# Gated short-convolution block followed by three-pattern windowed attention with gated output

A Trainium2 kernel in Tile, and a series of changes to it. Each change is traced through the code, then its result is given.

The first phase projects the normalised input through `conv_w_in`, applies a three-tap gated convolution, projects back with `conv_w_out` and adds the residual; fp32 products are built from F32R high and low parts in three matmuls. The attention phase queues the projections as `items` of costed thunks. It interleaves them through `fill` with the `A`, `B`, `C` and `D` steps of 24 units, each a pair of heads `hp` and a pattern `g`. PE runs that phase in code order under `tc.manual_schedule`, while ACT, DVE, GpSimd and the DMA queues are ordered by tracked dependencies and tile slots. Scores go through a softmax with a subtracted maximum, and for `g == 2` the three patterns are merged, gated and projected with `wo1` and `wo2`.

## The inputs

The reference program's inputs, by name, type and shape:

~~~text
x: float32 [1, 1024, 1024]
conv_norm: float32 [1, 1024]
conv_w_in: float32 [1, 1024, 8192]
conv_w: float32 [1, 3, 2048]
conv_w_out: float32 [1, 2048, 1024]
attn_norm: float32 [1, 1024]
attn_w_in: float32 [1, 1024, 10240]
attn_q_gain: float32 [1, 3, 64]
attn_k_gain: float32 [1, 3, 64]
attn_w_out: float32 [1, 1024, 1024]
rel_bias: float32 [32, 48]
~~~

## The kernel

This version passes the check below.

~~~python
import math
from contextlib import ExitStack
import numpy as np
import concourse.bass as bass
import concourse.tile as tile
from concourse import mybir
from concourse._compat import with_exitstack
F32 = mybir.dt.float32
F32R = mybir.dt.float32r
I32 = mybir.dt.int32
AF = mybir.ActivationFunctionType
OP = mybir.AluOpType
AX = mybir.AxisListType
PSUM = bass.MemoryType.PSUM
DRAM = bass.MemoryType.DRAM
P = 128
D = 1024
S = 1024
KT = D // P
HALF = 512
E = 2048
NE = E // P
H = 16
HP = H // 2
G = 3
EPS = 1e-6
NEG = -1.0e30
@with_exitstack
def trunk(ctx: ExitStack, tc: tile.TileContext, a, out):
    nc = tc.nc
    consts = ctx.enter_context(tc.tile_pool(name="consts", bufs=1))
    dram = ctx.enter_context(tc.tile_pool(name="dram", bufs=1, space=DRAM))
    bigp = ctx.enter_context(tc.tile_pool(name="bigp", bufs=1))
    wp = ctx.enter_context(tc.tile_pool(name="wp", bufs=4))
    def const(name, shape):
        t = consts.tile(shape, F32, name=name)
        nc.gpsimd.dma_start(t, a[name])
        return t
    def load_w(src, n=1024):
        lo = wp.tile([P, 1024], F32R, name="wlo", tag="wlo", bufs=3)[:, :n]
        hi = wp.tile([P, 1024], F32R, name="whi", tag="whi", bufs=3)[:, :n]
        raw = wp.tile([P, 1024], F32, name="wraw", tag="wraw", bufs=2)[:, :n]
        nc.sync.dma_start(raw, src)
        nc.scalar.activation(hi, raw, AF.Copy)
        nc.vector.tensor_tensor(lo, raw, hi.bitcast(F32), op=OP.subtract)
        return hi, lo
    def rsqrt(pool, src, n, name, y=None):
        if y is None:
            y = pool.tile([P, n], F32, name=name, tag=name)
        t = pool.tile([P, n], F32, name=name + "t", tag=name + "t")
        nc.vector.tensor_scalar(y.bitcast(I32), src.bitcast(I32), -0.5, 1597463007.0, op0=OP.mult, op1=OP.add)
        for _ in range(3):
            nc.vector.tensor_tensor(t, y, y, op=OP.mult)
            nc.vector.scalar_tensor_tensor(t, t, -0.5, src, op0=OP.mult, op1=OP.mult)
            nc.vector.scalar_tensor_tensor(y, t, 1.5, y, op0=OP.add, op1=OP.mult)
        return y
    g1 = const("conv_norm", [P, KT])
    ident = const("ident", [P, P])
    ones = consts.tile([P, 1], F32, name="ones")
    nc.gpsimd.memset(ones, 1.0)
    ms2 = consts.tile([P, 24], F32, name="ms2")
    sqacc = consts.tile([P, S], F32, name="sqacc")
    def mean_square(pool, acc, ps, n, view):
        for j in range(n):
            nc.tensor.matmul(ps[:, j:j + 1], view(acc, j), ones, start=True, stop=True)
    bigs = ExitStack()
    big = bigs.enter_context(tc.tile_pool(name="big", bufs=1))
    h = big.tile([P, KT, 2, S], F32R, name="h", tag="big")
    y32 = bigp.tile([P, NE, S], F32, name="y32", tag="big")
    x1d = dram.tile([KT, P, S], F32, name="x1d")
    vecd = dram.tile([G, H, 512], F32, name="vecd")
    sk0 = dram.tile([H, P * 385], F32, name="sk0")
    sk1 = dram.tile([H, P * 385], F32, name="sk1")
    sk2 = dram.tile([H, P * 257], F32, name="sk2")
    szd = dram.tile([HP, P, S], F32, name="szd")
    yd = dram.tile([HP, P, S], F32, name="yd")
    od = dram.tile([HP, S, 2, 132], F32, name="od")
    with tc.tile_pool(name="rp", bufs=1) as rp, tc.tile_pool(name="cps", bufs=7, space=PSUM) as cps, \
            tc.tile_pool(name="cst", bufs=1, space=PSUM) as cst:
        R = rp.tile([P, S], F32, name="R")
        R2 = rp.tile([P, S], F32, name="R2")
        def load_x(hf):
            cs = slice(hf * HALF, hf * HALF + HALF)
            for kt in range(KT):
                xt = y32[:, 8 + kt, cs]
                nc.sync.dma_start(xt, a["x"][hf, kt])
                hi, lo = h[:, kt, 0, cs], h[:, kt, 1, cs]
                nc.scalar.activation(hi, xt, AF.Copy, scale=g1[:, kt:kt + 1])
                nc.vector.scalar_tensor_tensor(lo, xt, g1[:, kt:kt + 1], hi.bitcast(F32), op0=OP.mult,
                                               op1=OP.subtract)
        def squares(hf):
            cs = slice(hf * HALF, hf * HALF + HALF)
            nc.scalar.activation(sqacc[:, cs], y32[:, 8, cs], AF.Square)
            for kt in range(1, KT):
                sq = y32[:, kt, cs]
                nc.scalar.activation(sq, y32[:, 8 + kt, cs], AF.Square)
                nc.gpsimd.tensor_tensor(sqacc[:, cs], sqacc[:, cs], sq, op=OP.add)
        def row_stats(hf):
            cs = slice(hf * HALF, hf * HALF + HALF)
            ps = cst.tile([P, HALF], F32, name="st", tag="st")
            mean_square(cp, sqacc, ps, 4, lambda t, j: t[:, hf * HALF + j * P:hf * HALF + (j + 1) * P])
            ms = cp.tile([P, 4], F32, name="ms", tag="ms")
            nc.vector.tensor_scalar(ms, ps[:, :4], 1.0 / D, EPS, op0=OP.mult, op1=OP.add)
            rt = rsqrt(cp, ms, 4, "rt")
            pb = cst.tile([P, HALF], F32, name="st", tag="st")
            for j in range(4):
                nc.tensor.transpose(pb[:, j * P:(j + 1) * P], rt[:, j:j + 1].to_broadcast([P, P]), ident)
            nc.scalar.activation(R[:, cs], pb, AF.Copy)
            nc.scalar.activation(R2[:, cs], R[:, cs], AF.Square)
        cw = const("conv_w", [P, NE, 3])
        g2 = const("attn_norm", [P, KT])
        def tables(vp, v):
            if v == 0:
                nc.gpsimd.dma_start(rel[:32], a["rel_bias"])
                nc.gpsimd.memset(rel[32:33], NEG)
            oh = vp.tile([33, 512], F32, name="oh", tag="oh", bufs=1)
            nc.gpsimd.dma_start(oh, a["onehot"][v])
            pv = cst.tile([P, HALF], F32, name="st", tag="st")
            nc.tensor.matmul(pv[:H], rel[:, v * H:(v + 1) * H], oh, start=True, stop=True)
            vs = vp.tile([H, 512], F32, name="vs", tag="vs", bufs=1)
            nc.scalar.activation(vs, pv[:H], AF.Copy)
            nc.gpsimd.dma_start(vecd[v], vs)
        def skew(v, h0):
            sk, w = ((sk0, 384), (sk1, 384), (sk2, 256))[v]
            nc.gpsimd.dma_start(sk[h0:h0 + 4].rearrange("h (i m) -> i h m", m=w + 1)[:, :, :w],
                                vecd[v, h0:h0 + 4][None, :, :w].to_broadcast([P, 4, w]))
        with tc.tile_pool(name="cp", bufs=2) as cp:
            rel = cp.tile([33, G * H], F32, name="rel", tag="rel", bufs=1)
            for e in range(NE):
                if e == 1:
                    for v in range(G):
                        tables(cp, v)
                elif 2 <= e < 14:
                    skew((e - 2) // 4, 4 * ((e - 2) % 4))
                vb = cp.tile([P, 2 + S], F32, name="vb", tag="vb")
                nc.gpsimd.memset(vb[:, 0:2], 0.0)
                us, sz, pB = {}, {}, {}
                W = {}
                def unit(k, hf):
                    evac(k, hf, products(k, hf))
                def products(k, hf):
                    cs = slice(hf * HALF, hf * HALF + HALF)
                    if k not in W:
                        W[k] = load_w(a["conv_w_in"][e, k])
                    whi, wlo = W[k]
                    ps = cps.tile([P, HALF], F32, name="pp", tag="pp")
                    for kt in range(KT):
                        ws = slice(kt * P, kt * P + P)
                        nc.tensor.matmul(ps, whi[:, ws], h[:, kt, 0, cs], start=(kt == 0), stop=False)
                        nc.tensor.matmul(ps, whi[:, ws], h[:, kt, 1, cs], start=False, stop=False)
                        nc.tensor.matmul(ps, wlo[:, ws], h[:, kt, 0, cs], start=False, stop=(kt == KT - 1))
                    return ps
                def evac(k, hf, ps):
                    cs = slice(hf * HALF, hf * HALF + HALF)
                    if k == 0:
                        us[hf] = cp.tile([P, HALF], F32, name="us", tag="us")
                        nc.vector.tensor_tensor(us[hf], ps, R2[:, cs], op=OP.mult)
                    elif k == 1:
                        nc.vector.tensor_tensor(vb[:, 2 + hf * HALF:2 + hf * HALF + HALF], ps, us[hf], op=OP.mult)
                    elif k == 2:
                        zs = cp.tile([P, HALF], F32, name="zs", tag="zs")
                        nc.vector.tensor_tensor(zs, ps, R[:, cs], op=OP.mult)
                        sz[hf] = cp.tile([P, HALF], F32, name="sz", tag="sz")
                        nc.scalar.activation(sz[hf], zs, AF.Silu)
                        nc.gpsimd.tensor_tensor(sz[hf], sz[hf], R[:, cs], op=OP.mult)
                    else:
                        t = cp.tile([P, HALF], F32, name="t", tag="t")
                        o = hf * HALF
                        nc.scalar.activation(t, vb[:, o:o + HALF], AF.Copy, scale=cw[:, e, 0:1])
                        nc.vector.scalar_tensor_tensor(t, vb[:, o + 1:o + 1 + HALF], cw[:, e, 1:2], t, op0=OP.mult,
                                                       op1=OP.add)
                        nc.vector.scalar_tensor_tensor(t, vb[:, o + 2:o + 2 + HALF], cw[:, e, 2:3], t, op0=OP.mult,
                                                       op1=OP.add)
                        nc.vector.tensor_tensor(t, ps, t, op=OP.mult)
                        nc.gpsimd.tensor_tensor(y32[:, e, cs], t, sz[hf], op=OP.mult)
                if e == 0:
                    W[0] = load_w(a["conv_w_in"][0, 0])
                    for hf in range(2):
                        load_x(hf)
                        ps = {k: products(k, hf) for k in range(3)}
                        squares(hf)
                        row_stats(hf)
                        for k in range(3):
                            evac(k, hf, ps[k])
                    unit(3, 0)
                    unit(3, 1)
                else:
                    for k in range(4):
                        for hf in range(2):
                            unit(k, hf)
    yhl = big.tile([P, NE, 2, HALF], F32R, name="yhl", tag="big")
    with tc.tile_pool(name="ops", bufs=7, space=PSUM) as ops, tc.tile_pool(name="op", bufs=3) as op, \
            tc.tile_pool(name="x1p", bufs=10) as x1p:
        x1t = {}
        h1 = None
        def split(hf):
            cs = slice(hf * HALF, hf * HALF + HALF)
            for kt in range(NE):
                hi, lo = yhl[:, kt, 0], yhl[:, kt, 1]
                nc.scalar.activation(hi, y32[:, kt, cs], AF.Copy)
                nc.vector.tensor_tensor(lo, y32[:, kt, cs], hi.bitcast(F32), op=OP.subtract)
        def make_h1(hf, dt):
            cs = slice(hf * HALF, hf * HALF + HALF)
            hi, lo = h1[:, dt, 0, cs], h1[:, dt, 1, cs]
            nc.scalar.activation(hi, x1t[hf, dt], AF.Copy, scale=g2[:, dt:dt + 1])
            nc.vector.scalar_tensor_tensor(lo, x1t[hf, dt], g2[:, dt:dt + 1], hi.bitcast(F32), op0=OP.mult,
                                           op1=OP.subtract)
        for hf in range(2):
            cs = slice(hf * HALF, hf * HALF + HALF)
            split(hf)
            if hf == 1:
                h1 = bigp.tile([P, KT, 2, S], F32R, name="h1", tag="big")
                for dt in range(KT):
                    make_h1(0, dt)
            for dt in range(KT):
                xt = op.tile([P, HALF], F32, name="xr", tag="xr")
                nc.gpsimd.dma_start(xt, a["x"][hf, dt])
                ps = ops.tile([P, HALF], F32, name="pp", tag="pp")
                for c in range(2):
                    whi, wlo = load_w(a["conv_w_out"][dt, c])
                    for k8 in range(8):
                        kt = c * 8 + k8
                        ws = slice(k8 * P, k8 * P + P)
                        nc.tensor.matmul(ps, whi[:, ws], yhl[:, kt, 0], start=(kt == 0), stop=False)
                        nc.tensor.matmul(ps, whi[:, ws], yhl[:, kt, 1], start=False, stop=False)
                        nc.tensor.matmul(ps, wlo[:, ws], yhl[:, kt, 0], start=False, stop=(kt == NE - 1))
                x1 = x1p.tile([P, HALF], F32, name="x1", tag="x1")
                x1t[hf, dt] = x1
                nc.vector.tensor_tensor(x1, ps, xt, op=OP.add)
                nc.gpsimd.dma_start(x1d[dt, :, cs], x1)
                if dt == 0:
                    nc.scalar.activation(sqacc[:, cs], x1, AF.Square)
                else:
                    sq = op.tile([P, HALF], F32, name="sq", tag="sq", bufs=2)
                    nc.scalar.activation(sq, x1, AF.Square)
                    nc.gpsimd.tensor_tensor(sqacc[:, cs], sqacc[:, cs], sq, op=OP.add)
                if hf == 1:
                    make_h1(1, dt)
    bigs.close()
    swap = const("swap", [P, P])
    gain = const("gain", [P, G, 2])
    rtok = consts.tile([P, 24], F32, name="rtok")
    er2 = consts.tile([P, 32], F32, name="er2")
    with tc.tile_pool(name="pp", bufs=3, space=PSUM) as pp, tc.tile_pool(name="sp", bufs=2, space=PSUM) as sp, \
            tc.tile_pool(name="ptp", bufs=1, space=PSUM) as ptp, tc.tile_pool(name="opp", bufs=2, space=PSUM) as opp, \
            tc.tile_pool(name="ap", bufs=2) as ap, tc.tile_pool(name="sm", bufs=2) as sm, \
            tc.manual_schedule(engines={mybir.EngineType.PE}):
        def temp(shape):
            t = ap.tile(shape, F32, name="tmp", tag="tmp", bufs=4)
            return t
        def raw_tile():
            t = ap.tile([P, HALF], F32, name="raw", tag="raw", bufs=4)
            return t
        def qk_tile(dt):
            t = ap.tile([P, S], dt, name="qk", tag="qk", bufs=10)
            return t
        R1 = sqacc
        def stats():
            ps = pp.tile([P, HALF], F32, name="pp", tag="pp")
            for g in range(G):
                mean_square(sm, sqacc, ps[:, 8 * g:], 8, lambda t, j: blk(t, g, j))
            nc.vector.tensor_scalar(ms2, ps[:, :24], 1.0 / D, EPS, op0=OP.mult, op1=OP.add)
            rsqrt(sm, ms2, 24, "rt", rtok)
        def spread():
            for hf in range(2):
                pb = pp.tile([P, HALF], F32, name="pp", tag="pp")
                for j in range(4):
                    b = hf * 4 + j
                    nc.tensor.transpose(pb[:, j * P:(j + 1) * P], rtok[:, b:b + 1].to_broadcast([P, P]), ident)
                nc.scalar.activation(R1[:, hf * HALF:(hf + 1) * HALF], pb, AF.Copy)
                pb2 = pp.tile([P, HALF], F32, name="pp", tag="pp")
                for j in range(4):
                    b = hf * 4 + j
                    nc.tensor.transpose(pb2[:, j * P:(j + 1) * P], ms2[:, b:b + 1].to_broadcast([P, P]), ident)
                mt = temp([P, HALF])
                nc.vector.transpose(mt.rearrange("p (c q) -> p c q", q=32), pb2.rearrange("p (c q) -> p c q", q=32))
                nc.vector.tensor_scalar(er2[:, hf * 16:(hf + 1) * 16],
                                        mt.rearrange("p (c q) -> p c q", q=32)[:, :, 0], 8.0 * EPS, None, op0=OP.mult)
        def blk(t, g, b):
            if g == 0:
                return t[:, b * P:(b + 1) * P]
            if g == 1:
                return t.rearrange("p (n s c) -> p c n s", n=2, c=4)[:, b // 2, b % 2]
            return t.rearrange("p (i r) -> p r i", r=8)[:, b]
        items = []
        marks = {}
        y2 = {}
        def item(load=None):
            it = {"load": load, "thunks": [], "w": None}
            items.append(it)
            return it
        def project(it, load, hfs, done):
            it = item(load) if it is None else it
            def kt_step(hf, kt):
                cs = slice(hf * HALF, hf * HALF + HALF)
                whi, wlo = it["w"]
                if kt == 0:
                    it["ps"] = pp.tile([P, HALF], F32, name="pp", tag="pp")
                ps = it["ps"]
                ws = slice(kt * P, kt * P + P)
                nc.tensor.matmul(ps, whi[:, ws], h1[:, kt, 0, cs], start=(kt == 0), stop=False)
                nc.tensor.matmul(ps, whi[:, ws], h1[:, kt, 1, cs], start=False, stop=False)
                nc.tensor.matmul(ps, wlo[:, ws], h1[:, kt, 0, cs], start=False, stop=(kt == KT - 1))
                if kt == KT - 1:
                    done(hf, ps)
            for hf in hfs:
                for kt in range(KT):
                    it["thunks"].append((0.645, lambda hf=hf, kt=kt: kt_step(hf, kt)))
        def proj_z(hp):
            def done(hf, ps):
                cs = slice(hf * HALF, hf * HALF + HALF)
                zs = temp([P, HALF])
                nc.vector.tensor_tensor(zs, ps, R1[:, cs], op=OP.mult)
                nc.scalar.activation(zs, zs, AF.Silu)
                nc.gpsimd.dma_start(szd[hp, :, cs], zs)
            project(None, lambda: load_w(a["wz"][hp]), (0, 1), done)
        QK = {}
        def proj_qk(hp, g):
            u = {}
            def done(which):
                def f(hf, ps):
                    if "st" not in u:
                        u["st"] = sm.tile([P, 2, 32], F32, name="st", tag="st")
                    raw = raw_tile()
                    u[which, hf] = raw
                    nc.scalar.activation(raw, ps, AF.Copy, scale=gain[:, g, which:which + 1])
                    sq = temp([P, HALF])
                    nc.scalar.activation(sq, ps, AF.Square)
                    nc.vector.tensor_reduce(out=u["st"][:, which, hf * 16:(hf + 1) * 16],
                                            in_=sq.rearrange("p (c q) -> p c q", q=32), op=OP.add, axis=AX.X,
                                            apply_transpose=True)
                return f
            for which in range(2):
                project(None, lambda which=which: load_w(a["wqk"][hp, g, which]), (0, 1), done(which))
            def norm():
                pst = pp.tile([P, HALF], F32, name="pp", tag="pp")
                nc.tensor.matmul(pst[:, :64], swap, u["st"].rearrange("p w c -> p (w c)"), start=True, stop=True)
                ag = sm.tile([P, 2, 32], F32, name="ag", tag="ag")
                nc.vector.scalar_tensor_tensor(ag, pst[:, :64].rearrange("p (w c) -> p w c", w=2), 8.0 / 64,
                                               er2[:, None, :].to_broadcast([P, 2, 32]), op0=OP.mult, op1=OP.add)
                u["ri"] = rsqrt(sm, ag.rearrange("p w c -> p (w c)"), 64, "ri")
                QK[hp, g] = [qk_tile(F32) for _ in range(2)] if g == 2 else [qk_tile(F32R) for _ in range(5)]
            def scale(which, hf):
                lo, up = slice(0, 64), slice(64, 128)
                t = QK[hp, g]
                cs = slice(hf * HALF, hf * HALF + HALF)
                raw = u[which, hf]
                rb = temp([P, HALF])
                nc.vector.transpose(rb.rearrange("p (c q) -> p c q", q=32),
                                    u["ri"][:, which * 32 + hf * 16:which * 32 + (hf + 1) * 16, None]
                                    .to_broadcast([P, 16, 32]))
                if g == 2:
                    nc.gpsimd.tensor_tensor(t[which][:, cs], raw, rb, op=OP.mult)
                    return
                q0, q1, ql, k0, k1 = t
                q0f, q1f, k0f, k1f = (x.bitcast(F32) for x in (q0, q1, k0, k1))
                nc.vector.tensor_tensor(raw, raw, rb, op=OP.mult)
                if which == 0:
                    nc.scalar.activation(q0[lo, cs], raw[lo], AF.Copy)
                    nc.scalar.activation(q0[up, cs], raw[lo], AF.Copy)
                    nc.scalar.activation(q1[lo, cs], raw[up], AF.Copy)
                    nc.scalar.activation(q1[up, cs], raw[up], AF.Copy)
                    nc.vector.tensor_tensor(ql[lo, cs], raw[lo], q0f[lo, cs], op=OP.subtract)
                    nc.vector.tensor_tensor(ql[up, cs], raw[up], q1f[up, cs], op=OP.subtract)
                else:
                    nc.scalar.activation(k0[lo, cs], raw[lo], AF.Copy)
                    nc.scalar.activation(k1[up, cs], raw[up], AF.Copy)
                    nc.vector.tensor_tensor(k0[up, cs], raw[lo], k0f[lo, cs], op=OP.subtract)
                    nc.vector.tensor_tensor(k1[lo, cs], raw[up], k1f[up, cs], op=OP.subtract)
            return [norm] + [lambda w=w, hf=hf: scale(w, hf) for hf in range(2) for w in range(2)]
        VS = {}
        def proj_v(quad, g):
            it = item(lambda: (load_w(a["wv"][quad, g, 0]), load_w(a["wv"][quad, g, 1])))
            wide = {}
            def step(b, kt):
                if (quad, g) not in VS:
                    VS[quad, g] = ap.tile([P, 8, 256], F32, name="V", tag="V")
                V = VS[quad, g]
                if b % 2 == 0 and kt == 0:
                    wide["ps"] = pp.tile([P, 2, 256], F32, name="pp", tag="pp")
                ps = wide["ps"][:, b % 2]
                whi, wlo = it["w"][kt // 4]
                ws = slice((kt % 4) * 256, (kt % 4) * 256 + 256)
                hs, hl = blk(h1[:, kt, 0], g, b), blk(h1[:, kt, 1], g, b)
                nc.tensor.matmul(ps, hs, whi[:, ws], start=(kt == 0), stop=False)
                nc.tensor.matmul(ps, hs, wlo[:, ws], start=False, stop=False)
                nc.tensor.matmul(ps, hl, whi[:, ws], start=False, stop=(kt == KT - 1))
                if kt == KT - 1 and b % 2:
                    for j in (b - 1, b):
                        nc.scalar.activation(V[:, j], wide["ps"][:, j % 2], AF.Copy,
                                             scale=rtok[:, 8 * g + j:8 * g + j + 1])
            for b in range(8):
                for kt in range(KT):
                    it["thunks"].append((0.325, lambda b=b, kt=kt: step(b, kt)))
        flip = [0]
        def copy(dst, src):
            flip[0] += 1
            if flip[0] % 2:
                nc.vector.tensor_copy(dst, src)
            else:
                nc.scalar.activation(dst, src, AF.Copy)
        def attention(hp, g):
            u = {}
            quad = hp // 2
            lo, up = slice(0, 64), slice(64, 128)
            def begin():
                bt = []
                n = 128 if g == 2 else 256
                sk, w = ((sk0, 384), (sk1, 384), (sk2, 256))[g]
                for s in range(2):
                    b0 = ap.tile([P, 256], F32, name="bt", tag="bt", bufs=4)
                    nc.gpsimd.dma_start(b0[:, :n], sk[2 * hp + s, 127:127 + P * w]
                                        .rearrange("(i m) -> i m", m=w)[:, :n])
                    bt.append(b0)
                u["bt"] = bt
                if g == 2:
                    u["or"] = ap.tile([P, 8, 2, 132], F32, name="or", tag="or", bufs=1)
                    nc.gpsimd.dma_start(u["or"], od[hp].rearrange("(i r) g e -> i r g e", r=8))
                    u["sz"] = ap.tile([P, S], F32, name="sz", tag="sz")
                    nc.gpsimd.dma_start(u["sz"], szd[hp])
                u["nl"] = sm.tile([P, 8, 4], F32, name="nl", tag="nl", bufs=3)
            def nml(j, s):
                return u["nl"][:, j, s:s + 1], u["nl"][:, j, 2 + s:3 + s]
            def make(s, js, po_new, po_last, first):
                st = {}
                hs = lo if s == 0 else up
                def A():
                    if first:
                        begin()
                    t = QK[hp, g]
                    ps = sp.tile([P, 4, P], F32, name="ps", tag="ps")
                    xs = ap.tile([P, 4, P], F32, name="xs", tag="xs")
                    st["xs"] = xs
                    st["c"] = []
                    todo = []
                    for n, j in enumerate(js):
                        if g == 2:
                            nc.tensor.matmul(ps[:, n], blk(t[0], 2, j)[hs], blk(t[1], 2, j)[hs], start=True, stop=True)
                            x0, nk, vb = n, 1, [j]
                            bias = u["bt"][s][:, 0:128]
                        else:
                            alone = j == 0 if g == 0 else j % 2 == 0
                            x0, nk = 2 * n, 1 if alone else 2
                            vb = [j] if alone else [j - 1, j]
                            bias = u["bt"][s][:, 128:256] if alone else u["bt"][s]
                            ql, q, k = t[2], t[s], t[3 + s]
                            if g == 0:
                                kv = k[:, 0:256] if alone else k[:, (j - 1) * P:(j + 1) * P]
                            else:
                                kv = k.rearrange("p (m c) -> p c m", c=4)[:, j // 2]
                            out_ = ps[:, x0:x0 + 2]
                            nc.tensor.matmul(out_, blk(q, g, j), kv, start=True, stop=False)
                            nc.tensor.matmul(out_, blk(ql, g, j)[hs], kv[hs], start=False, stop=True)
                        st["c"] += [(x0 + i, j, vb[i], i == 0, i == nk - 1) for i in range(nk)]
                        todo.append((x0, nk, j, bias))
                    for x0, nk, j, bias in todo:
                        nm, L = nml(j, s)
                        x = xs[:, x0:x0 + nk].rearrange("p a b -> p (a b)")
                        nc.vector.tensor_tensor_reduce(out=x, in0=ps[:, x0:x0 + nk].rearrange("p a b -> p (a b)"),
                                                       in1=bias, op0=OP.add, op1=OP.min, scale=-1.0, scalar=3e38,
                                                       accum_out=nm)
                        nc.scalar.activation(x, x, AF.Exp, bias=nm, scale=-1.0, accum_out=L)
                def B():
                    pt = ptp.tile([P, 4, P], F32, name="pt", tag="pt")
                    n = len(st["c"])
                    for i, c in enumerate(st["c"]):
                        nc.tensor.transpose(pt[:, i], st["xs"][:, c[0]], ident)
                    pts = ap.tile([P, 4, P], F32, name="pts", tag="pts")
                    copy(pts[:, :n], pt[:, :n])
                    st["pts"] = pts
                def C():
                    if po_new:
                        u["po"] = opp.tile([P, 4, P], F32, name="po", tag="po")
                    po = u["po"]
                    V = VS[quad, g]
                    c0 = (hp % 2) * 128 + 64 * s
                    for i, (x, j, vb, f, l) in enumerate(st["c"]):
                        nc.tensor.matmul(po[:, j % 4, 64 * s:64 * s + 64], st["pts"][:, i], V[:, vb, c0:c0 + 64],
                                         start=f, stop=l)
                    if po_last:
                        finish(js[-1] // 4)
                return [A, B, C]
            def finish(q):
                if g < 2:
                    ow = ap.tile([P, 4, 132], F32, name="ow", tag="ow", bufs=1)
                    copy(ow[:, :, 0:128], u["po"])
                    nc.gpsimd.tensor_copy(ow[:, :, 128:132], u["nl"][:, 4 * q:4 * q + 4])
                    if g == 0:
                        nc.gpsimd.dma_start(od[hp, :, 0].rearrange("(b t) e -> t b e", b=8)[:, 4 * q:4 * q + 4], ow)
                    else:
                        for c in range(2):
                            nc.gpsimd.dma_start(od[hp, :, 1].rearrange("(n s c) e -> s c n e", n=2, c=4)[:, 2 * q + c],
                                                ow[:, 2 * c:2 * c + 2])
                    return
                r4 = slice(4 * q, 4 * q + 4)
                po, or_, nm, L = u["po"], u["or"], u["nl"][:, :, 0:2], u["nl"][:, :, 2:4]
                f = sm.tile([P, 4, 3, 2], F32, name="f", tag="f")
                den = sm.tile([P, 4, 3, 2], F32, name="den", tag="den")
                mx = sm.tile([P, 4, 1, 2], F32, name="mx", tag="mx")
                nc.vector.tensor_tensor(mx[:, :, 0], or_[:, r4, 0, 128:130], or_[:, r4, 1, 128:130], op=OP.min)
                nc.vector.tensor_tensor(mx[:, :, 0], mx[:, :, 0], nm[:, r4], op=OP.min)
                nc.vector.tensor_tensor(f[:, :, 0:2], mx.to_broadcast([P, 4, 2, 2]), or_[:, r4, :, 128:130],
                                        op=OP.subtract)
                nc.vector.tensor_tensor(f[:, :, 2], mx[:, :, 0], nm[:, r4], op=OP.subtract)
                nc.scalar.activation(f, f, AF.Exp)
                nc.vector.tensor_tensor(den[:, :, 0:2], f[:, :, 0:2], or_[:, r4, :, 130:132], op=OP.mult)
                nc.vector.tensor_tensor(den[:, :, 2], f[:, :, 2], L[:, r4], op=OP.mult)
                nc.vector.tensor_tensor(den[:, :, 0], den[:, :, 0], den[:, :, 1], op=OP.add)
                nc.vector.tensor_tensor(mx[:, :, 0], den[:, :, 0], den[:, :, 2], op=OP.add)
                nc.vector.reciprocal(mx, mx)
                nc.vector.tensor_tensor(f, f, mx.to_broadcast([P, 4, 3, 2]), op=OP.mult)
                oa, ob, oc = temp([P, 4, 2, 64]), temp([P, 4, 2, 64]), temp([P, 4, 2, 64])
                def weigh(eng, o, i, w):
                    eng.tensor_tensor(o, i, f[:, :, w, :, None].to_broadcast([P, 4, 2, 64]), op=OP.mult)
                weigh(nc.vector, oa, po.rearrange("p r (s e) -> p r s e", s=2), 2)
                weigh(nc.gpsimd, ob, or_[:, r4, 0, 0:128].rearrange("p r (s e) -> p r s e", s=2), 0)
                weigh(nc.gpsimd, oc, or_[:, r4, 1, 0:128].rearrange("p r (s e) -> p r s e", s=2), 1)
                nc.gpsimd.tensor_tensor(ob, ob, oc, op=OP.add)
                nc.vector.tensor_tensor(oa, oa, ob, op=OP.add)
                u["oa", q] = oa
            def D(q):
                pt = ptp.tile([P, 4, P], F32, name="pt", tag="pt")
                for rr in range(4):
                    nc.tensor.transpose(pt[:, rr], u["oa", q][:, rr].rearrange("p s e -> p (s e)"), ident)
                yv = u["sz"].rearrange("p (i r) -> p r i", r=8)[:, 4 * q:4 * q + 4]
                nc.vector.tensor_tensor(yv, pt, yv, op=OP.mult)
                if q == 1:
                    if hp < 6:
                        nc.gpsimd.dma_start(yd[hp], u["sz"])
                    else:
                        split_y(hp, u["sz"])
            steps = []
            for q in range(2):
                for s in range(2):
                    for js in ([[4 * q, 4 * q + 1, 4 * q + 2, 4 * q + 3]] if g == 2 else
                               [[4 * q, 4 * q + 1], [4 * q + 2, 4 * q + 3]]):
                        first = not steps
                        po_new = s == 0 and js[0] == 4 * q
                        po_last = s == 1 and js[-1] == 4 * q + 3
                        steps.append(make(s, js, po_new, po_last, first))
                        if g == 2 and po_last:
                            steps[-1] += [lambda: None, lambda q=q: D(q)]
            return steps
        units = []
        for quad in range(4):
            for g in range(G):
                for hp in (2 * quad, 2 * quad + 1):
                    units.append((hp, g))
        def place(th, fs, gap):
            for i, f in enumerate(fs):
                th.insert((5, 7, 10, 13, 16)[i] * gap + i, (0.15 if i == 0 else 0.0, f))
        pending = None
        for n, (hp, g) in enumerate(units):
            norm = proj_qk(hp, g)
            if pending is not None:
                place(items[pending[0]]["thunks"], pending[1], 1 if pending[2] else 2)
            pending = (len(items), norm, hp % 2 == 1)
            if hp % 2 == 0:
                proj_v(hp // 2, g)
            if n == 0:
                items[1]["thunks"].insert(4, (5.0, stats))
                items[1]["thunks"].append((2.0, spread))
                for i in range(HP):
                    proj_z(i)
            marks[hp, g] = len(items)
        def load_y(kt):
            t = qk_tile(F32)
            nc.sync.dma_start(t, yd[kt])
            return t
        def split_y(kt, src):
            if kt < 2:
                y2[kt] = [qk_tile(F32R), qk_tile(F32R)]
            else:
                if "t" not in y2:
                    y2["t"] = bigp.tile([P, KT, 2, S], F32R, name="y2", tag="big")
                y2[kt] = [y2["t"][:, kt, 0], y2["t"][:, kt, 1]]
            hi, lo = y2[kt]
            for hf in range(2):
                cs = slice(hf * HALF, hf * HALF + HALF)
                nc.scalar.activation(hi[:, cs], src[:, cs], AF.Copy)
                nc.vector.tensor_tensor(lo[:, cs], src[:, cs], hi[:, cs].bitcast(F32), op=OP.subtract)
        def early():
            y2["raw"] = [load_y(0), load_y(1)]
            split_y(0, y2["raw"][0])
            split_y(1, y2["raw"][1])
            y2["raw"] += [load_y(2), load_y(3)]
        def late():
            split_y(2, y2["raw"][2])
            split_y(3, y2["raw"][3])
            for kt in (4, 5):
                split_y(kt, load_y(kt))
        part = {}
        def out1(dt):
            it = item(lambda: load_w(a["wo1"][dt], 768))
            def step(hf, kt):
                cs = slice(hf * HALF, hf * HALF + HALF)
                if dt == 0 and hf == 0 and kt == 0:
                    late()
                if hf == 0 and kt == 0:
                    if dt < 6:
                        part[dt] = qk_tile(F32)
                    else:
                        if dt == 6:
                            part["t"] = ap.tile([P, 2, S], F32, name="V", tag="V")
                        part[dt] = part["t"][:, dt - 6]
                    nc.gpsimd.dma_start(part[dt], x1d[dt])
                whi, wlo = it["w"]
                if kt == 0:
                    it["ps"] = pp.tile([P, HALF], F32, name="pp", tag="pp")
                ps = it["ps"]
                ws = slice(kt * P, kt * P + P)
                hi, lo = y2[kt]
                nc.tensor.matmul(ps, whi[:, ws], hi[:, cs], start=(kt == 0), stop=False)
                nc.tensor.matmul(ps, whi[:, ws], lo[:, cs], start=False, stop=False)
                nc.tensor.matmul(ps, wlo[:, ws], hi[:, cs], start=False, stop=(kt == 5))
                if kt == 5:
                    nc.vector.tensor_tensor(part[dt][:, cs], ps, part[dt][:, cs], op=OP.add)
            for hf in range(2):
                for kt in range(6):
                    it["thunks"].append((0.645, lambda hf=hf, kt=kt: step(hf, kt)))
        tail = len(items)
        for dt in range(KT):
            out1(dt)
        items[tail - 1]["thunks"].insert(8, (0.0, early))
        items[tail]["thunks"][:0] = [x for fn in pending[1] for x in ((1.5, lambda: None), (0.0, fn))]
        flat = []
        ends = {}
        for n, it in enumerate(items):
            if n == 0:
                flat.append((0, lambda it=it: it.update(w=it["load"]())))
            if n + 1 < len(items) and items[n + 1]["load"]:
                flat.append((0, lambda nx=items[n + 1]: nx.update(w=nx["load"]())))
            flat += it["thunks"]
            for k, v in marks.items():
                if v == n:
                    ends[k] = sum(c for c, _ in flat)
        pos = [0, 0.0]
        def fill(to):
            while pos[0] < len(flat) and pos[1] < to:
                c, f = flat[pos[0]]
                f()
                pos[0] += 1
                pos[1] += c
        LEAD = 14.0
        steps = []
        total = sum(c for c, _ in flat)
        for n, un in enumerate(units):
            st = attention(*un)
            t0 = ends[un] + LEAD
            t1 = ends[units[n + 1]] + LEAD if n + 1 < len(units) else t0 + 12.0
            for i, x in enumerate(st):
                steps.append((t0 + (t1 - t0) * i / len(st), (t1 - t0) / len(st), x))
        for k in range(len(steps) + 4):
            for lag in range(5):
                if 0 <= k - lag < len(steps) and lag < len(steps[k - lag][2]):
                    if k < len(steps):
                        fill(steps[k][0] + steps[k][1] * lag / 3)
                    with tc.high_priority(offset=400):
                        steps[k - lag][2][lag]()
        fill(1e9)
        w2 = [load_w(a["wo2"][i]) for i in range(2)]
        for dt in range(KT):
            ws = slice(dt * P, dt * P + P)
            for hf in range(2):
                cs = slice(hf * HALF, hf * HALF + HALF)
                ps = pp.tile([P, HALF], F32, name="pp", tag="pp")
                for i in range(2):
                    hi, lo = y2[6 + i]
                    nc.tensor.matmul(ps, w2[i][0][:, ws], hi[:, cs], start=(i == 0), stop=False)
                    nc.tensor.matmul(ps, w2[i][0][:, ws], lo[:, cs], start=False, stop=False)
                    nc.tensor.matmul(ps, w2[i][1][:, ws], hi[:, cs], start=False, stop=(i == 1))
                nc.vector.tensor_tensor(part[dt][:, cs], ps, part[dt][:, cs], op=OP.add)
                nc.sync.dma_start(out[dt, :, cs], part[dt][:, cs])
def t5_bucket(dist):
    d = np.maximum(dist, 1).astype(np.float32)
    large = 16 + (np.log(d / np.float32(16)) / np.float32(math.log(2048 / 16)) * np.float32(16)).astype(np.int32)
    return np.where(dist < 16, dist, np.minimum(large, 31))
def onehots():
    oh = np.zeros((G, 33, 512), np.float32)
    m = np.arange(512)
    n = 127 - m
    for v, (step, dil, ok) in enumerate([
            (255 - m, 1, m < 383),
            (255 - m, 4, m < 383),
            (n // 2, 16, (m < 255) & (n % 2 == 0))]):
        ok = ok & (step >= 0) & (step <= 128)
        row = np.where(ok, t5_bucket(np.clip(step, 0, 128) * dil), 32)
        oh[v, row, m] = 1.0
    return oh
def blocks(w, kt, n):
    k, c = w.shape
    return np.ascontiguousarray(w.reshape(k // (kt * P), kt, P, c // n, n).transpose(3, 0, 2, 1, 4)
                                .reshape(c // n, k // (kt * P), P, kt * n))
def kernel(x, conv_norm, conv_w_in, conv_w, conv_w_out, attn_norm, attn_w_in, attn_q_gain, attn_k_gain, attn_w_out,
           rel_bias):
    import concourse.bacc as bacc
    from concourse.bass_utils import run_bass_kernel_spmd
    f = np.ascontiguousarray
    xT = np.asarray(x)[0].T
    wi = np.asarray(conv_w_in)[0].reshape(D, 4, NE, P)
    aw = np.asarray(attn_w_in)[0]
    qkv = aw[:, :G * 3 * D].reshape(D, G, 3, D)
    sw = np.zeros((P, P), np.float32)
    for p in range(P):
        sw[p, (p // 64) * 64 + p % 32] = 1.0
        sw[p, (p // 64) * 64 + 32 + p % 32] = 1.0
    arrays = {
        "x": f(xT.reshape(KT, P, 2, HALF).transpose(2, 0, 1, 3)),
        "conv_norm": f(np.asarray(conv_norm)[0].reshape(KT, P).T),
        "attn_norm": f(np.asarray(attn_norm)[0].reshape(KT, P).T),
        "conv_w_in": f(wi[:, [2, 1, 3, 0]].reshape(KT, P, 4, NE, P).transpose(3, 2, 1, 0, 4).reshape(NE, 4, P, D)),
        "conv_w": f(np.asarray(conv_w)[0].reshape(3, NE, P).transpose(2, 1, 0)),
        "conv_w_out": blocks(np.asarray(conv_w_out)[0], 8, P),
        "wqk": f(qkv[:, :, 0:2].reshape(KT, P, G, 2, HP, P).transpose(4, 2, 3, 1, 0, 5).reshape(HP, G, 2, P, D)),
        "wv": f(qkv[:, :, 2].reshape(2, 4, P, G, 4, 256).transpose(4, 3, 0, 2, 1, 5).reshape(4, G, 2, P, D)),
        "wz": blocks(aw[:, G * 3 * D:], 8, P)[:, 0],
        "wo1": blocks(np.asarray(attn_w_out)[0, :768], 6, P)[:, 0],
        "wo2": f(np.asarray(attn_w_out)[0, 768:].reshape(2, P, D)),
        "gain": f(np.tile(np.stack([np.asarray(attn_q_gain)[0], np.asarray(attn_k_gain)[0]], 1), (1, 1, 2))
                  .transpose(2, 0, 1)),
        "rel_bias": f(np.asarray(rel_bias)),
        "onehot": onehots(),
        "ident": np.eye(P, dtype=np.float32),
        "swap": sw,
    }
    nc = bacc.Bacc("TRN2", target_bir_lowering=False, num_devices=1)
    args = {n: nc.dram_tensor(f"in_{n}", v.shape, mybir.dt.from_np(v.dtype), kind="ExternalInput").ap()
            for n, v in arrays.items()}
    o = nc.dram_tensor("out_x", (KT, P, S), F32, kind="ExternalOutput").ap()
    with tile.TileContext(nc, schedule_with_timeline_sim=True) as tc:
        trunk(tc, args, o)
    r = run_bass_kernel_spmd(nc, [{f"in_{n}": v for n, v in arrays.items()}], core_ids=[0])
    return f(r.results[0]["out_x"].reshape(D, S).T).reshape(1, S, D)
~~~

## The check

Each version is built for the chip and then run in the instruction-level simulator with its race detector on. The run must end, and the outputs must be finite and agree with the reference within bounds. A version can fail by a data race (a PSUM bank conflict among them), a semaphore race, a deadlock, NaN or inf, wrong values, a read of memory that it has not written, or a refusal by the build. The simulator fills memory that was never written with NaN and refuses most reads of bytes that still belong to an earlier tile. Tile gives a tile its slot at its first write; tiles of one tag take their slots in the order in which the code first writes them, while other ready work may be reordered; a deadlock over slots is found when the kernel is built.

## Change 1, to the kernel above

~~~diff
--- before.py
+++ after.py
@@ -548,7 +548,7 @@
                     units.append((hp, g))
         def place(th, fs, gap):
             for i, f in enumerate(fs):
-                th.insert((5, 7, 10, 13, 16)[i] * gap + i, (0.15 if i == 0 else 0.0, f))
+                th.insert((i + 1) * (gap - 1) + i, (0.15 if i == 0 else 0.0, f))
         pending = None
         for n, (hp, g) in enumerate(units):
             norm = proj_qk(hp, g)
~~~

The change replaces the fixed table in `place` with a formula that inserts `norm` and the four `scale` steps nearer the start of the host item's thunks. Two things are to be checked: whether the `qk` slots those `scale` writes take can be freed by the `A` steps of an earlier unit without a circular wait, and whether `u["st"]` and `er2` are complete before `norm` reads them.

`qk` has ten slots and a unit with `g < 2` takes five, so the `scale` writes that `place` inserts for unit n need slots from units up to n - 2, and after the `scale` steps that fill them only `A` matmuls read those. For an odd `hp` the five steps now stand at indices 0 to 4 of the next unit's first item. By the thunk costs the last `A` of unit n - 2 is issued at least 1.2 before that item begins. For an even `hp` they stand at 1, 3, 5, 7 and 9 of the `proj_v` item, and `scale(0, 0)` can come one `proj_v` step ahead of that last `A`. No PE instruction between the two reads the new tiles, and `proj_v` evacuates into `V`, never into `raw`. PE reaches the `A` and the slots come free.

The four `tensor_reduce` writes of `u["st"]` belong to the unit's own two projection items, both ahead of the host item. `spread` ends `items[1]` and writes both halves of `er2`; the first `norm` is at index 1 of `items[2]`. Every tracked read follows its writes.

Verdict: it passes the check.

Result: the version passed the check.

## Change 2, to the kernel above

This one passes the check and is taken as given; some later changes start from it.

~~~diff
--- before.py
+++ after.py
@@ -75,6 +75,7 @@
     szd = dram.tile([HP, P, S], F32, name="szd")
     yd = dram.tile([HP, P, S], F32, name="yd")
     od = dram.tile([HP, S, 2, 132], F32, name="od")
+    rd = dram.tile([2, HALF], F32, name="rd")
     with tc.tile_pool(name="rp", bufs=1) as rp, tc.tile_pool(name="cps", bufs=7, space=PSUM) as cps, \
             tc.tile_pool(name="cst", bufs=1, space=PSUM) as cst:
         R = rp.tile([P, S], F32, name="R")
~~~

## Change 3, on top of change 2

~~~diff
--- before.py
+++ after.py
@@ -58,11 +58,39 @@
     ident = const("ident", [P, P])
     ones = consts.tile([P, 1], F32, name="ones")
     nc.gpsimd.memset(ones, 1.0)
-    ms2 = consts.tile([P, 24], F32, name="ms2")
+    ms2 = consts.tile([P, 8], F32, name="ms2")
+    rtok = consts.tile([P, 24], F32, name="rtok")
+    er2 = consts.tile([P, 32], F32, name="er2")
     sqacc = consts.tile([P, S], F32, name="sqacc")
     def mean_square(pool, acc, ps, n, view):
         for j in range(n):
             nc.tensor.matmul(ps[:, j:j + 1], view(acc, j), ones, start=True, stop=True)
+    def stats(hf, pool, tmp):
+        h4 = slice(4 * hf, 4 * hf + 4)
+        ps = pool.tile([P, HALF], F32, name="pp", tag="pp")
+        mean_square(tmp, sqacc, ps, 4, lambda t, j: t[:, hf * HALF + j * P:hf * HALF + (j + 1) * P])
+        nc.vector.tensor_scalar(ms2[:, h4], ps[:, :4], 1.0 / D, EPS, op0=OP.mult, op1=OP.add)
+        rsqrt(tmp, ms2[:, h4], 4, "rt", rtok[:, h4])
+    def spread(hf, pool, tmp):
+        cs = slice(hf * HALF, hf * HALF + HALF)
+        for src in (rtok, ms2):
+            pb = pool.tile([P, HALF], F32, name="pp", tag="pp")
+            for j in range(4):
+                b = hf * 4 + j
+                nc.tensor.transpose(pb[:, j * P:(j + 1) * P], src[:, b:b + 1].to_broadcast([P, P]), ident)
+            if src is rtok:
+                nc.scalar.activation(R1[:, cs], pb, AF.Copy)
+                nc.gpsimd.dma_start(rd[hf:hf + 1], R1[0:1, cs])
+            else:
+                mt = tmp.tile([P, HALF], F32, name="tmp", tag="tmp")
+                mc = mt.rearrange("p (c q) -> p c q", q=32)
+                nc.vector.transpose(mc, pb.rearrange("p (c q) -> p c q", q=32))
+                nc.vector.tensor_scalar(er2[:, hf * 16:(hf + 1) * 16], mc[:, :, 0], 8.0 * EPS, None, op0=OP.mult)
+        if hf == 1:
+            nc.gpsimd.dma_start(rtok[:, 8:16].rearrange("p (n c) -> p n c", n=2),
+                                rd.rearrange("n (s c) -> s n c", c=4))
+            nc.gpsimd.dma_start(rtok[:, 16:24], rd.rearrange("n (s c) -> (n s) c", c=8))
+    R1 = sqacc
     bigs = ExitStack()
     big = bigs.enter_context(tc.tile_pool(name="big", bufs=1))
     h = big.tile([P, KT, 2, S], F32R, name="h", tag="big")
@@ -237,13 +265,15 @@
                     nc.gpsimd.tensor_tensor(sqacc[:, cs], sqacc[:, cs], sq, op=OP.add)
                 if hf == 1:
                     make_h1(1, dt)
+                    if dt == 1:
+                        stats(0, ops, op)
+                    elif dt == 2:
+                        spread(0, ops, op)
     bigs.close()
     swap = const("swap", [P, P])
     gain = const("gain", [P, G, 2])
-    rtok = consts.tile([P, 24], F32, name="rtok")
-    er2 = consts.tile([P, 32], F32, name="er2")
-    with tc.tile_pool(name="pp", bufs=3, space=PSUM) as pp, tc.tile_pool(name="sp", bufs=2, space=PSUM) as sp, \
-            tc.tile_pool(name="ptp", bufs=1, space=PSUM) as ptp, tc.tile_pool(name="opp", bufs=2, space=PSUM) as opp, \
+    with tc.tile_pool(name="opp", bufs=2, space=PSUM) as opp, tc.tile_pool(name="ptp", bufs=1, space=PSUM) as ptp, \
+            tc.tile_pool(name="pp", bufs=3, space=PSUM) as pp, tc.tile_pool(name="sp", bufs=2, space=PSUM) as sp, \
             tc.tile_pool(name="ap", bufs=2) as ap, tc.tile_pool(name="sm", bufs=2) as sm, \
             tc.manual_schedule(engines={mybir.EngineType.PE}):
         def temp(shape):
@@ -255,28 +285,6 @@
         def qk_tile(dt):
             t = ap.tile([P, S], dt, name="qk", tag="qk", bufs=10)
             return t
-        R1 = sqacc
-        def stats():
-            ps = pp.tile([P, HALF], F32, name="pp", tag="pp")
-            for g in range(G):
-                mean_square(sm, sqacc, ps[:, 8 * g:], 8, lambda t, j: blk(t, g, j))
-            nc.vector.tensor_scalar(ms2, ps[:, :24], 1.0 / D, EPS, op0=OP.mult, op1=OP.add)
-            rsqrt(sm, ms2, 24, "rt", rtok)
-        def spread():
-            for hf in range(2):
-                pb = pp.tile([P, HALF], F32, name="pp", tag="pp")
-                for j in range(4):
-                    b = hf * 4 + j
-                    nc.tensor.transpose(pb[:, j * P:(j + 1) * P], rtok[:, b:b + 1].to_broadcast([P, P]), ident)
-                nc.scalar.activation(R1[:, hf * HALF:(hf + 1) * HALF], pb, AF.Copy)
-                pb2 = pp.tile([P, HALF], F32, name="pp", tag="pp")
-                for j in range(4):
-                    b = hf * 4 + j
-                    nc.tensor.transpose(pb2[:, j * P:(j + 1) * P], ms2[:, b:b + 1].to_broadcast([P, P]), ident)
-                mt = temp([P, HALF])
-                nc.vector.transpose(mt.rearrange("p (c q) -> p c q", q=32), pb2.rearrange("p (c q) -> p c q", q=32))
-                nc.vector.tensor_scalar(er2[:, hf * 16:(hf + 1) * 16],
-                                        mt.rearrange("p (c q) -> p c q", q=32)[:, :, 0], 8.0 * EPS, None, op0=OP.mult)
         def blk(t, g, b):
             if g == 0:
                 return t[:, b * P:(b + 1) * P]
@@ -559,8 +567,8 @@
             if hp % 2 == 0:
                 proj_v(hp // 2, g)
             if n == 0:
-                items[1]["thunks"].insert(4, (5.0, stats))
-                items[1]["thunks"].append((2.0, spread))
+                items[1]["thunks"].insert(4, (1.0, lambda: stats(1, pp, sm)))
+                items[2]["thunks"].insert(16, (1.0, lambda: spread(1, pp, ap)))
                 for i in range(HP):
                     proj_z(i)
             marks[hp, g] = len(items)
~~~

The change computes the attention row statistics per half, fills `rtok` columns 8 to 23 through `rd` instead of matmuls, and reorders the PSUM pools. Two things are to be checked: whether `spread(1, pp, ap)` writes `er2[:, 16:32]` ahead of the first `norm` that reads it, and whether the column order written into `rtok[:, 8:16]` is the block order that `blk` uses for `g == 1`.

`spread(1, pp, ap)` is inserted at index 16 of `items[2]["thunks"]`. At `n == 1`, `place` with `gap` 2 then inserts `norm` at index 10. So `norm` reads all 32 columns of `er2` while `er2[:, 16:32]` is unwritten. The columns are at fault too: `"p (n c) -> p n c"` fills column 8 + 4n + c, whereas `blk` uses c = `b // 2` and n = `b % 2`, which is column 8 + 2c + n. Both faults need the kernel to run before they show.

A third is met while the code is being traced. `temp` takes tag `tmp` of pool `ap` with `bufs=4`, first in `sq = temp([P, HALF])` of `items[0]`. Later `spread(1, pp, ap)` calls `tmp.tile([P, HALF], F32, name="tmp", tag="tmp")` on the same pool without `bufs`, so it asks for the default of `ap`, which is 2. Tiles of one tag share one set of slots, and that set cannot be both 4 and 2. `spread(0, ops, op)` is accepted, since `op` has no other `tmp`. The build stops at this call.

Verdict: the build refuses it.

Result: the version was refused by the build.

~~~text
AssertionError: In a pool, same tags must have the same bufs, align_bytes and offset, but bufs 2 != 4 or align_bytes 32 != 32 or offset None != None for tmp
  line 666, in trunk: fill(steps[k][0] + steps[k][1] * lag / 3)
  line 650, in fill: f()
  line 571, in <lambda>: items[2]["thunks"].insert(16, (1.0, lambda: spread(1, pp, ap)))
  line 85, in spread: mt = tmp.tile([P, HALF], F32, name="tmp", tag="tmp")
~~~

## Change 4, on top of change 1

~~~diff
--- before.py
+++ after.py
@@ -553,7 +553,7 @@
         for n, (hp, g) in enumerate(units):
             norm = proj_qk(hp, g)
             if pending is not None:
-                place(items[pending[0]]["thunks"], pending[1], 1 if pending[2] else 2)
+                place(items[pending[0]]["thunks"], pending[1], 5 if pending[2] else 10)
             pending = (len(items), norm, hp % 2 == 1)
             if hp % 2 == 0:
                 proj_v(hp // 2, g)
@@ -568,8 +568,11 @@
             nc.sync.dma_start(t, yd[kt])
             return t
         def split_y(kt, src):
-            if kt < 2:
-                y2[kt] = [qk_tile(F32R), qk_tile(F32R)]
+            if kt == 0:
+                hl = ap.tile([P, 2, S], F32R, name="V", tag="V")
+                y2[0] = [hl[:, 0], hl[:, 1]]
+            elif kt == 1:
+                y2[1] = [qk_tile(F32R), qk_tile(F32R)]
             else:
                 if "t" not in y2:
                     y2["t"] = bigp.tile([P, KT, 2, S], F32R, name="y2", tag="big")
~~~

The change spaces `norm` and `scale` further apart through larger `gap` values and moves the `y2[0]` pair from two `qk` tiles to one `V` tile. Two things are to be checked: whether the `V` slot for `y2[0]` is freed by `C` steps that PE runs before `out1` first reads `y2[0]`, and whether `raw` slots are freed without waiting on the next unit's `done`.

`V` has two slots; when `early` splits `y2[0]` they belong to quad 3, `g` 1 and 2. Let E be the cost at the end of `items[tail - 1]`. The first `out1` step stands at E + 7.5, and the last `C` of unit (7, 1) only after `fill` reaches E + 14.3. PE would wait for `y2[0]` ahead of the `C` that frees its slot. That circle lies in the tail.

An earlier one closes at unit (1, 0). With `gap` 5, `norm` and `scale(0, 0)` go to indices 4 and 9 of the next unit's first item, and the `kt == 7` step of half 0 is at 8. Its `done` wants a fifth `raw` with all four held. Its `sq` Square reads the same PSUM bank and is serialised behind the `raw` copy. `sq` and the `rb` of `scale(0, 0)` share tag `tmp` and are first written in that order. So `raw` waits for `scale`, `scale` for `rb`, `rb` for `sq`, and `sq` for `raw`. Three unevacuated `pp` tiles fill up, and PE stops.

Verdict: it deadlocks.

Result: the version deadlocked.

~~~text
DeadlockException: Deadlock detected!
Tile bt_7669 (needed by I-7670, InstDMACopy from kernel.py::412) is waiting for a slot of tag 'bt' (without tag= or offset=, a tile's tag is its name) of pool 'ap' (bufs=4); all of that tag's slots are held by bt_6741, bt_6743, bt_7109, bt_7111.
Tile sz_11331 (needed by I-11332, InstDMACopy from kernel.py::420) is waiting for a slot of tag 'sz' (without tag= or offset=, a tile's tag is its name) of pool 'ap' (bufs=2); all of that tag's slots are held by sz_8578, sz_8900.
Tile raw_6763 (needed by I-6764, InstActivation from kernel.py::326) is waiting for a slot of tag 'raw' (without tag= or offset=, a tile's tag is its name) of pool 'ap' (bufs=4); all of that tag's slots are held by raw_6594, raw_6624, raw_6660, raw_6690.
[cut]
~~~

## Change 5, on top of change 2

~~~diff
--- before.py
+++ after.py
@@ -58,11 +58,39 @@
     ident = const("ident", [P, P])
     ones = consts.tile([P, 1], F32, name="ones")
     nc.gpsimd.memset(ones, 1.0)
-    ms2 = consts.tile([P, 24], F32, name="ms2")
+    ms2 = consts.tile([P, 8], F32, name="ms2")
+    rtok = consts.tile([P, 24], F32, name="rtok")
+    er2 = consts.tile([P, 32], F32, name="er2")
     sqacc = consts.tile([P, S], F32, name="sqacc")
     def mean_square(pool, acc, ps, n, view):
         for j in range(n):
             nc.tensor.matmul(ps[:, j:j + 1], view(acc, j), ones, start=True, stop=True)
+    def stats(hf, pool, tmp):
+        h4 = slice(4 * hf, 4 * hf + 4)
+        ps = pool.tile([P, HALF], F32, name="pp", tag="pp")
+        mean_square(tmp, sqacc, ps, 4, lambda t, j: t[:, hf * HALF + j * P:hf * HALF + (j + 1) * P])
+        nc.vector.tensor_scalar(ms2[:, h4], ps[:, :4], 1.0 / D, EPS, op0=OP.mult, op1=OP.add)
+        rsqrt(tmp, ms2[:, h4], 4, "rt", rtok[:, h4])
+    def spread(hf, pool, tmp):
+        cs = slice(hf * HALF, hf * HALF + HALF)
+        for src in (rtok, ms2):
+            pb = pool.tile([P, HALF], F32, name="pp", tag="pp")
+            for j in range(4):
+                b = hf * 4 + j
+                nc.tensor.transpose(pb[:, j * P:(j + 1) * P], src[:, b:b + 1].to_broadcast([P, P]), ident)
+            if src is rtok:
+                nc.scalar.activation(R1[:, cs], pb, AF.Copy)
+                nc.gpsimd.dma_start(rd[hf:hf + 1], R1[0:1, cs])
+            else:
+                mt = tmp.tile([P, HALF], F32, name="tmp", tag="tmp", bufs=4 if hf else 1)
+                mc = mt.rearrange("p (c q) -> p c q", q=32)
+                nc.vector.transpose(mc, pb.rearrange("p (c q) -> p c q", q=32))
+                nc.vector.tensor_scalar(er2[:, hf * 16:(hf + 1) * 16], mc[:, :, 0], 8.0 * EPS, None, op0=OP.mult)
+        if hf == 1:
+            nc.gpsimd.dma_start(rtok[:, 8:16].rearrange("p (n c) -> p n c", n=2),
+                                rd.rearrange("n (s c) -> s n c", c=4))
+            nc.gpsimd.dma_start(rtok[:, 16:24], rd.rearrange("n (s c) -> (n s) c", c=8))
+    R1 = sqacc
     bigs = ExitStack()
     big = bigs.enter_context(tc.tile_pool(name="big", bufs=1))
     h = big.tile([P, KT, 2, S], F32R, name="h", tag="big")
@@ -237,11 +265,13 @@
                     nc.gpsimd.tensor_tensor(sqacc[:, cs], sqacc[:, cs], sq, op=OP.add)
                 if hf == 1:
                     make_h1(1, dt)
+                    if dt == 1:
+                        stats(0, ops, op)
+                    elif dt == 2:
+                        spread(0, ops, op)
     bigs.close()
     swap = const("swap", [P, P])
     gain = const("gain", [P, G, 2])
-    rtok = consts.tile([P, 24], F32, name="rtok")
-    er2 = consts.tile([P, 32], F32, name="er2")
     with tc.tile_pool(name="pp", bufs=3, space=PSUM) as pp, tc.tile_pool(name="sp", bufs=2, space=PSUM) as sp, \
             tc.tile_pool(name="ptp", bufs=1, space=PSUM) as ptp, tc.tile_pool(name="opp", bufs=2, space=PSUM) as opp, \
             tc.tile_pool(name="ap", bufs=2) as ap, tc.tile_pool(name="sm", bufs=2) as sm, \
@@ -255,28 +285,6 @@
         def qk_tile(dt):
             t = ap.tile([P, S], dt, name="qk", tag="qk", bufs=10)
             return t
-        R1 = sqacc
-        def stats():
-            ps = pp.tile([P, HALF], F32, name="pp", tag="pp")
-            for g in range(G):
-                mean_square(sm, sqacc, ps[:, 8 * g:], 8, lambda t, j: blk(t, g, j))
-            nc.vector.tensor_scalar(ms2, ps[:, :24], 1.0 / D, EPS, op0=OP.mult, op1=OP.add)
-            rsqrt(sm, ms2, 24, "rt", rtok)
-        def spread():
-            for hf in range(2):
-                pb = pp.tile([P, HALF], F32, name="pp", tag="pp")
-                for j in range(4):
-                    b = hf * 4 + j
-                    nc.tensor.transpose(pb[:, j * P:(j + 1) * P], rtok[:, b:b + 1].to_broadcast([P, P]), ident)
-                nc.scalar.activation(R1[:, hf * HALF:(hf + 1) * HALF], pb, AF.Copy)
-                pb2 = pp.tile([P, HALF], F32, name="pp", tag="pp")
-                for j in range(4):
-                    b = hf * 4 + j
-                    nc.tensor.transpose(pb2[:, j * P:(j + 1) * P], ms2[:, b:b + 1].to_broadcast([P, P]), ident)
-                mt = temp([P, HALF])
-                nc.vector.transpose(mt.rearrange("p (c q) -> p c q", q=32), pb2.rearrange("p (c q) -> p c q", q=32))
-                nc.vector.tensor_scalar(er2[:, hf * 16:(hf + 1) * 16],
-                                        mt.rearrange("p (c q) -> p c q", q=32)[:, :, 0], 8.0 * EPS, None, op0=OP.mult)
         def blk(t, g, b):
             if g == 0:
                 return t[:, b * P:(b + 1) * P]
@@ -559,8 +567,8 @@
             if hp % 2 == 0:
                 proj_v(hp // 2, g)
             if n == 0:
-                items[1]["thunks"].insert(4, (5.0, stats))
-                items[1]["thunks"].append((2.0, spread))
+                items[1]["thunks"].insert(4, (1.0, lambda: stats(1, pp, sm)))
+                items[2]["thunks"].insert(4, (1.0, lambda: spread(1, pp, ap)))
                 for i in range(HP):
                     proj_z(i)
             marks[hp, g] = len(items)
~~~

The change splits `stats` and `spread` by half, runs the first half during the output projection, and gathers `rtok` columns 8 to 23 through `rd`. Two things are to be checked: whether both halves of `er2` are written before the first `norm` reads them, and whether each column of `rtok[:, 8:16]` holds the tokens that `blk` selects for the same block when `g == 1`.

`spread(0, ops, op)` writes `er2[:, 0:16]` at `dt == 2` of the second output half. `spread(1, pp, ap)` sits at index 4 of `items[2]["thunks"]`, and `place` puts the first `norm` at index 10 of the same list. Both halves are written ahead of the read. The tag `tmp` in `ap` asks for 4 slots in both places, as `temp` does.

`rd[n]` holds the scale of token 512n + t at position t. The pattern `"n (s c) -> s n c"` with `c=4` sends token 512n + 4s + c to partition s, and `"p (n c) -> p n c"` sends it to column 8 + 4n + c. `blk` for `g == 1` selects `[:, b // 2, b % 2]` of `"p c n s"`, so block b is c = `b // 2`, n = `b % 2`, and its column must be 8 + 2c + n. The two agree only for b = 0 and b = 7. Column 9 receives n = 0, c = 1, but block 1 is n = 1, c = 0.

`proj_v` applies `scale=rtok[:, 8 * g + j:8 * g + j + 1]`, so six of the eight `V` blocks for `g == 1` are scaled by other tokens' statistics. Every byte is written and ordered; the values are wrong.

Verdict: it gives wrong values.

Result: the version gave wrong values.

~~~text
output 0 (1, 1024, 1024): relative error 3.363e-02 (under 2e-2 is asked for); farthest at (0, 2, 634): 39.38030242919922 for 34.37125778198242
~~~

## Change 6, on top of change 2

~~~diff
--- before.py
+++ after.py
@@ -58,11 +58,40 @@
     ident = const("ident", [P, P])
     ones = consts.tile([P, 1], F32, name="ones")
     nc.gpsimd.memset(ones, 1.0)
-    ms2 = consts.tile([P, 24], F32, name="ms2")
+    ms2 = consts.tile([P, 8], F32, name="ms2")
+    rtok = consts.tile([P, 24], F32, name="rtok")
+    er2 = consts.tile([P, 32], F32, name="er2")
     sqacc = consts.tile([P, S], F32, name="sqacc")
     def mean_square(pool, acc, ps, n, view):
         for j in range(n):
             nc.tensor.matmul(ps[:, j:j + 1], view(acc, j), ones, start=True, stop=True)
+    def stats(hf, pool, tmp):
+        h4 = slice(4 * hf, 4 * hf + 4)
+        ps = pool.tile([P, HALF], F32, name="pp", tag="pp")
+        mean_square(tmp, sqacc, ps, 4, lambda t, j: t[:, hf * HALF + j * P:hf * HALF + (j + 1) * P])
+        nc.vector.tensor_scalar(ms2[:, h4], ps[:, :4], 1.0 / D, EPS, op0=OP.mult, op1=OP.add)
+        rsqrt(tmp, ms2[:, h4], 4, "rt", rtok[:, h4])
+    def spread(hf, pool, tmp):
+        cs = slice(hf * HALF, hf * HALF + HALF)
+        for src in (rtok, ms2):
+            pb = pool.tile([P, HALF], F32, name="pp", tag="pp")
+            for j in range(4):
+                b = hf * 4 + j
+                nc.tensor.transpose(pb[:, j * P:(j + 1) * P], src[:, b:b + 1].to_broadcast([P, P]), ident)
+            if src is rtok:
+                nc.scalar.activation(R1[:, cs], pb, AF.Copy)
+                nc.gpsimd.dma_start(rd[hf:hf + 1], R1[0:1, cs])
+            else:
+                mt = tmp.tile([P, HALF], F32, name="tmp", tag="tmp", bufs=4 if hf else 1)
+                mc = mt.rearrange("p (c q) -> p c q", q=32)
+                nc.vector.transpose(mc, pb.rearrange("p (c q) -> p c q", q=32))
+                nc.vector.tensor_scalar(er2[:, hf * 16:(hf + 1) * 16], mc[:, :, 0], 8.0 * EPS, None, op0=OP.mult)
+        if hf == 1:
+            for n in range(2):
+                nc.gpsimd.dma_start(rtok[:, 8:16].rearrange("p (c n) -> p n c", n=2)[:, n],
+                                    rd[n].rearrange("(s c) -> s c", c=4))
+            nc.gpsimd.dma_start(rtok[:, 16:24], rd.rearrange("n (s c) -> (n s) c", c=8))
+    R1 = sqacc
     bigs = ExitStack()
     big = bigs.enter_context(tc.tile_pool(name="big", bufs=1))
     h = big.tile([P, KT, 2, S], F32R, name="h", tag="big")
@@ -237,13 +266,15 @@
                     nc.gpsimd.tensor_tensor(sqacc[:, cs], sqacc[:, cs], sq, op=OP.add)
                 if hf == 1:
                     make_h1(1, dt)
+                    if dt == 1:
+                        stats(0, ops, op)
+                    elif dt == 2:
+                        spread(0, ops, op)
     bigs.close()
     swap = const("swap", [P, P])
     gain = const("gain", [P, G, 2])
-    rtok = consts.tile([P, 24], F32, name="rtok")
-    er2 = consts.tile([P, 32], F32, name="er2")
-    with tc.tile_pool(name="pp", bufs=3, space=PSUM) as pp, tc.tile_pool(name="sp", bufs=2, space=PSUM) as sp, \
-            tc.tile_pool(name="ptp", bufs=1, space=PSUM) as ptp, tc.tile_pool(name="opp", bufs=2, space=PSUM) as opp, \
+    with tc.tile_pool(name="opp", bufs=2, space=PSUM) as opp, tc.tile_pool(name="ptp", bufs=1, space=PSUM) as ptp, \
+            tc.tile_pool(name="pp", bufs=3, space=PSUM) as pp, tc.tile_pool(name="sp", bufs=2, space=PSUM) as sp, \
             tc.tile_pool(name="ap", bufs=2) as ap, tc.tile_pool(name="sm", bufs=2) as sm, \
             tc.manual_schedule(engines={mybir.EngineType.PE}):
         def temp(shape):
@@ -255,28 +286,6 @@
         def qk_tile(dt):
             t = ap.tile([P, S], dt, name="qk", tag="qk", bufs=10)
             return t
-        R1 = sqacc
-        def stats():
-            ps = pp.tile([P, HALF], F32, name="pp", tag="pp")
-            for g in range(G):
-                mean_square(sm, sqacc, ps[:, 8 * g:], 8, lambda t, j: blk(t, g, j))
-            nc.vector.tensor_scalar(ms2, ps[:, :24], 1.0 / D, EPS, op0=OP.mult, op1=OP.add)
-            rsqrt(sm, ms2, 24, "rt", rtok)
-        def spread():
-            for hf in range(2):
-                pb = pp.tile([P, HALF], F32, name="pp", tag="pp")
-                for j in range(4):
-                    b = hf * 4 + j
-                    nc.tensor.transpose(pb[:, j * P:(j + 1) * P], rtok[:, b:b + 1].to_broadcast([P, P]), ident)
-                nc.scalar.activation(R1[:, hf * HALF:(hf + 1) * HALF], pb, AF.Copy)
-                pb2 = pp.tile([P, HALF], F32, name="pp", tag="pp")
-                for j in range(4):
-                    b = hf * 4 + j
-                    nc.tensor.transpose(pb2[:, j * P:(j + 1) * P], ms2[:, b:b + 1].to_broadcast([P, P]), ident)
-                mt = temp([P, HALF])
-                nc.vector.transpose(mt.rearrange("p (c q) -> p c q", q=32), pb2.rearrange("p (c q) -> p c q", q=32))
-                nc.vector.tensor_scalar(er2[:, hf * 16:(hf + 1) * 16],
-                                        mt.rearrange("p (c q) -> p c q", q=32)[:, :, 0], 8.0 * EPS, None, op0=OP.mult)
         def blk(t, g, b):
             if g == 0:
                 return t[:, b * P:(b + 1) * P]
@@ -559,8 +568,8 @@
             if hp % 2 == 0:
                 proj_v(hp // 2, g)
             if n == 0:
-                items[1]["thunks"].insert(4, (5.0, stats))
-                items[1]["thunks"].append((2.0, spread))
+                items[1]["thunks"].insert(4, (1.0, lambda: stats(1, pp, sm)))
+                items[2]["thunks"].insert(4, (1.0, lambda: spread(1, pp, ap)))
                 for i in range(HP):
                     proj_z(i)
             marks[hp, g] = len(items)
~~~

The change computes row statistics per half, fills `rtok[:, 8:16]` with two strided DMAs from `rd` and `rtok[:, 16:24]` with one, and reorders the PSUM pools. Two things are to be checked: whether those columns match the tokens `blk` selects for each block, and whether each half of `sqacc` is complete and read by `stats` before `spread` overwrites it as `R1`.

`rd[n]` holds the scale of token 512n + t at position t, taken from row 0 of `R1`. The loop over `n` sends token 512n + 4s + c to partition s, column 8 + 2c + n. `blk` for `g == 1` reads c = `b // 2`, n = `b % 2`, so block b = 2c + n has the same 128 tokens. `rd.rearrange("n (s c) -> (n s) c", c=8)` sends token 8i + r to partition i, column 16 + r, which is block r for `g == 2`. These reads are under `if hf == 1:`, traced after both writes of `rd`.

`sqacc[:, 0:512]` takes its eight contributions while `hf` is 0. `stats(0, ops, op)` reads it at `dt == 1` of the next half and `spread(0, ops, op)` overwrites it at `dt == 2`. The other half is complete when that loop ends; `stats(1, pp, sm)` is in `items[1]` and `spread(1, pp, ap)` in `items[2]`. Each copy into `R1` needs transposes of `rtok`, which need the sums of `stats`, so the overwrite follows the read. `proj_z` reads `R1` only from `items[3]` on.

Verdict: it passes the check.

Result: the version passed the check.

## Change 7, on top of change 6

~~~diff
--- before.py
+++ after.py
@@ -273,8 +273,8 @@
     bigs.close()
     swap = const("swap", [P, P])
     gain = const("gain", [P, G, 2])
-    with tc.tile_pool(name="opp", bufs=2, space=PSUM) as opp, tc.tile_pool(name="ptp", bufs=1, space=PSUM) as ptp, \
-            tc.tile_pool(name="pp", bufs=3, space=PSUM) as pp, tc.tile_pool(name="sp", bufs=2, space=PSUM) as sp, \
+    with tc.tile_pool(name="pp", bufs=3, space=PSUM) as pp, tc.tile_pool(name="sp", bufs=2, space=PSUM) as sp, \
+            tc.tile_pool(name="ptp", bufs=1, space=PSUM) as ptp, tc.tile_pool(name="opp", bufs=2, space=PSUM) as opp, \
             tc.tile_pool(name="ap", bufs=2) as ap, tc.tile_pool(name="sm", bufs=2) as sm, \
             tc.manual_schedule(engines={mybir.EngineType.PE}):
         def temp(shape):
~~~

The change opens the PSUM pools of the attention phase in the order `pp`, `sp`, `ptp`, `opp`, so each takes different banks, with tags and buffer counts unchanged. Two things are to be checked: whether the first write to every bank waits for the last access to the `ops` tile that held it, and whether those waits can all be met under the fixed PE order.

Each PSUM tile here is 2 KiB per partition, one of the eight banks that the Trainium skill's page "PSUM — Partial Sum Buffer" gives. `ops` had seven; the new pools take 3 + 2 + 1 + 2 = 8, and a bank outside `ops` was last held in the convolution phase, which is earlier still. The 19 `ops` tiles are 16 projections, one from `stats(0, ops, op)` and two from `spread(0, ops, op)`. Their last accesses are the add into `x1`, the `tensor_scalar` into `ms2`, the copy into `R1` and the transpose into `mc`. A tile's release depends on all its accessors, and whichever pool now covers a bank, its first write waits for that release.

PE runs the attention phase in code order, and the code puts all of it after the output projection. The four kinds of last access need the PE work of that earlier phase, its weight and `xt` loads and SBUF slots. The ten `x1p` slots are freed by `make_h1`, the store to `x1d` and the Square, all of the same phase. None needs an attention matmul. Every wait points to earlier work, so no order of the pools can close a circle.

Verdict: it passes the check.

Result: the version passed the check.
